# A change to a kernel

A Trainium2 kernel in raw Bass for eight cores. Each change is traced through the code before it is run; then its result is given, and at the end why.

## The inputs

From the reference program:

~~~python
D_MODEL = 1024
BATCH = 1
SEQ = 512
DEPTH = 1
MEM_LEN = 256
MEM_HEADS = 4
MEM_HEAD_DIM = D_MODEL // 8
RET_HEADS = 4
RET_QK_DIM = D_MODEL // 8
RET_V_DIM = D_MODEL // 4
RET_CHUNK = 128
ROPE_BASE = 10000.0
POOL_WINDOWS = (2, 4, 8, 16)
POOL_GROUP = D_MODEL // 8
POOL_WIDTH = POOL_GROUP * len(POOL_WINDOWS)
FFN_HIDDEN = 4 * D_MODEL
N_BRANCHES = 3
EPS = 1e-6
RET_QK_W = RET_HEADS * RET_QK_DIM
RET_V_W = RET_HEADS * RET_V_DIM
MEM_Q_W = MEM_HEADS * MEM_HEAD_DIM
COL_SIZES = (RET_QK_W, RET_QK_W, RET_V_W, RET_V_W, POOL_WIDTH, MEM_Q_W, N_BRANCHES * D_MODEL)
COL_SPLITS = tuple(int(s) for s in np.cumsum(COL_SIZES)[:-1])
IN_PROJ_W = int(sum(COL_SIZES))
kernel_name = "hybrid_retention_pool_memory_encoder"
_drawn_inputs = setup_inputs
def setup_inputs(seed: int = 0) -> dict:
    key = jax.random.key(seed)
    ks = jax.random.split(key, 20)
    f32 = jnp.float32
    def dense(k, shape, fan_in):
        return jax.random.normal(k, shape, f32) * (fan_in ** -0.5)
    base = 1.0 - 2.0 ** (-5.0 - jnp.arange(RET_HEADS, dtype=f32))
    base_logit = jnp.log(base) - jnp.log1p(-base)
    decay_logit = base_logit[None, None, :] + 0.05 * jax.random.normal(ks[3], (DEPTH, 2, RET_HEADS), f32)
    return {
        "x": jax.random.normal(ks[0], (BATCH, SEQ, D_MODEL), f32),
        "mem": jax.random.normal(ks[1], (BATCH, MEM_LEN, D_MODEL), f32),
        "w_in": dense(ks[2], (DEPTH, D_MODEL, IN_PROJ_W), D_MODEL),
        "ret_decay_logit": decay_logit,
        "w_ret_o": dense(ks[4], (DEPTH, RET_V_W, D_MODEL), RET_V_W),
        "w_pool_grp": dense(ks[5], (DEPTH, len(POOL_WINDOWS), POOL_GROUP, POOL_GROUP), POOL_GROUP),
        "pool_scale": 1.0 + 0.1 * jax.random.normal(ks[6], (DEPTH, POOL_WIDTH), f32),
        "w_pool_o": dense(ks[7], (DEPTH, POOL_WIDTH, D_MODEL), POOL_WIDTH),
        "w_mem_kv": dense(ks[8], (DEPTH, D_MODEL, 2 * MEM_Q_W), D_MODEL),
        "w_mem_o": dense(ks[9], (DEPTH, MEM_Q_W, D_MODEL), MEM_Q_W),
        "w_out": dense(ks[10], (DEPTH, D_MODEL, D_MODEL), D_MODEL),
        "w_ff1": dense(ks[11], (DEPTH, D_MODEL, FFN_HIDDEN), D_MODEL),
        "w_ff2": dense(ks[12], (DEPTH, FFN_HIDDEN, D_MODEL), FFN_HIDDEN),
        "norm1_g": 1.0 + 0.05 * jax.random.normal(ks[13], (DEPTH, D_MODEL), f32),
        "norm2_g": 1.0 + 0.05 * jax.random.normal(ks[14], (DEPTH, D_MODEL), f32),
        "mem_norm_g": 1.0 + 0.05 * jax.random.normal(ks[15], (D_MODEL,), f32),
        "final_norm_g": 1.0 + 0.05 * jax.random.normal(ks[16], (D_MODEL,), f32),
    }
def setup_inputs(seed=0):
    import zlib
    import numpy as np
    out = dict(_drawn_inputs(seed))
    spreads = {}
    factors = {'mem_norm_g': 8.0, 'pool_scale': 4.135, 'norm2_g': 3.112}
    for name, (base, spread) in spreads.items():
        noise = np.random.default_rng([zlib.crc32(name.encode()), seed]).standard_normal(out[name].shape)
        drawn = base * np.exp(spread * noise) if base else spread * noise
        out[name] = __import__('jax').numpy.asarray(drawn.astype(out[name].dtype))
    for name, factor in factors.items():
        out[name] = (out[name] * factor).astype(out[name].dtype)
    return out
~~~

## The kernel

This version passes the check below. Parts that the changes do not touch are left out, as marked.

~~~python
from contextlib import ExitStack
import numpy as np
import concourse.bass as bass
from concourse import mybir
FP32 = mybir.dt.float32
FP32R = mybir.dt.float32r
ALU = mybir.AluOpType
ACT = mybir.ActivationFunctionType
AX = mybir.AxisListType
CORES = 8
P = 128
D = 1024
S = 512
TOK = S // CORES
KD = D // P
TT = S // P
M = 256
MT = M // P
HEADS = 4
VD = 256
HALF = D // 2
POOL_WINDOWS = (2, 4, 8, 16)
HALO = max(POOL_WINDOWS) // 2
NEAR = TOK + 2 * HALO
OWN = slice(HALO, HALO + TOK)
HIDDEN = 4 * D
FF_GROUPS = HIDDEN // D
EPS = 1e-6
QK_SCALE = float(P) ** -0.5
BLOCK = 2048
RING = 10
CHUNKS = 3
KB = 1024
SBUF_BASE, SBUF_END = 16512, 229344
STAGES, BLOCKS = {}, 0
for _name, _count in (("k", 2), ("qm", 4), ("gate_r", 4), ("gate_p", 4), ("mk", 2), ("pool", 2), ("gate_m", 4),
                      ("g", 4), ("v", 4), ("o_pool", 2), ("mv", 2), ("o_ret", 4), ("o_mem", 2), ("out", 4),
                      ("ff1_0", 4), ("ff1_1", 4), ("ff1_2", 4), ("ff1_3", 4), ("ff2", 16)):
    STAGES[_name] = (BLOCKS, _count)
    BLOCKS += _count
BANK_USES = ([f"xt{t}{c}" for t in range(TT) for c in range(2)] + [f"k{i}" for i in range(HEADS)]
             + ["qm", "gate_r", "qmT"] + [f"mt{t}{c}" for t in range(MT) for c in range(2)] + ["gate_p"]
             + [f"mk{i}" for i in range(HEADS)] + ["sT0", "sT1", "pool", "ms", "gate_m", "g"]
             + [f"G{q}" for q in range(4)] + ["eT", "mix", "vx", "vy", "yT"] + [f"am{q}" for q in range(4)]
             + ["o_pool", "retT", "ax", "ay", "o_ret", "attT", "o_mem0", "o_mem1", "mrgT0", "out0", "mrgT1", "out1", "x1T0",
                "x1T1"]
             + ["ff1_0", "norm2", "ff1_1", "hidT0", "gain_f", "ff1_2", "hidT1", "ff1_3", "hidT2", "ff2", "hidT3",
                "norm_f"])
BANK_OF = {name: (n % 8, n // 8) for n, name in enumerate(BANK_USES)}
KEY_STAGES = ("k", "mk")
BY_BLOCKS = {"vx": "v", "vy": "v", "ax": "mv", "ay": "mv", "o_mem1": "o_mem", "out1": "out"}
KEY_BLOCKS = [n for stage in KEY_STAGES for n in range(STAGES[stage][0], sum(STAGES[stage]))]
def used_count(n):
    return n + 1 - sum(b <= n for b in KEY_BLOCKS)
def encoder_kernel(nc, x_rot, x_half, mem, stream, params, ident_d, cos_d, sin_d, dist_d, band_d, pair_d,
                   grp_d, gain_rows_d, sel_d, out):
    ctx = ExitStack()
    with ctx:
        top = [SBUF_BASE]
        def at(name, offset, width, dtype=FP32, parts=P):
            assert offset + 4 * width <= SBUF_END, name
            return nc.alloc_sbuf_tensor_at(name, [parts, width], dtype, offset=offset)
        def sb(name, width, dtype=FP32, parts=P):
            offset = -(-top[0] // 32) * 32
            top[0] = offset + 4 * width
            return at(name, offset, width, dtype, parts)
        def region(kb):
            here = [top[0]]
            top[0] += kb * KB
            end = top[0]
            def placed(name, width, dtype=FP32, parts=P):
                offset, here[0] = here[0], here[0] + 4 * width
                assert here[0] <= end, name
                return at(name, offset, width, dtype, parts)
            def again():
                here[0] = end - kb * KB
            return placed, again
        def sem(name):
            return ctx.enter_context(nc.semaphore(name))
        def tiles(t, width):
            return t[:, :].rearrange("p (k s) -> p k s", s=width)
        def r32(ap):
            return ap.bitcast(FP32)
        ring = [sb(f"ring{s}", BLOCK) for s in range(RING)]
        placed, again = region(16)
# ... lines 86 to 88 left out
        memT_hi, memT_lo = tiles(mr_hi, M), tiles(mr_lo, M)
        mem_hi, mem_lo = tiles(mr_hi, D), tiles(mr_lo, D)
        placed, again = region(32)
# ... lines 92 to 100 left out
        placed, again = region(8)
        mem_nat = tiles(placed("mem_nat", MT * D), D)
        again()
        amT = tiles(placed("amT", KD * 256), 256)
        placed, again = region(8)
        kT = tiles(placed("kT", HEADS * S), S)
        again()
        GT = tiles(placed("GT", KD * 256), 256)
        wk_hi, wk_lo = sb("wk_hi", CHUNKS * S, FP32R), sb("wk_lo", CHUNKS * S, FP32R)
        sT_hi, sT_lo = wk_hi[:, 0:2 * S], wk_lo[:, 0:2 * S]
        aT_hi, aT_lo = wk_hi[:, 2 * S:3 * S], wk_lo[:, 2 * S:3 * S]
        placed, again = region(26)
        cos, sin = placed("cos", S), placed("sin", S)
        dist, far, near = (placed(n, TT * TOK) for n in ("dist", "far", "near"))
        swapped = [placed(f"swapped{b}", S) for b in range(2)]
        k_cos, k_sin = placed("k_cos", S), [placed(f"k_sin{b}", S) for b in range(2)]
        mem_squares = placed("mem_squares", D)[:, :]
        qm_nat = placed("qm_nat", S)
        q_swap, q_cos, q_sin = (placed(n, HEADS * TOK) for n in ("q_swap", "q_cos", "q_sin"))
        again()
        pool_nat, expo, scores = placed("pool_nat", S), placed("expo", S), placed("scores", 2 * S)
        mixT, swish, o_nat, att_nat = placed("mixT", 256), placed("swish", S), placed("o_nat", S), placed("att_nat", 256)
        gain_rows, sel = placed("gain_rows", S, parts=2), placed("sel", P, parts=2)
        mkT = tiles(sb("mkT", HEADS * M), M)
        placed, again = region(4)
        junk = placed("square_junk", D)
        again()
        decay = placed("decay", TT * HEADS * TOK)
        hN = tiles(sb("h_near", KD * NEAR), NEAR)
        qT, mqT = sb("qT", HEADS * TOK), sb("mqT", HEADS * TOK)
# ... lines 131 to 134 left out
        g1, g_mem, g2 = (par[:, KD * j:KD * (j + 1)] for j in range(3))
# ... lines 136 to 140 left out
        row_max, row_sum, row_inv = tiny("row_max", 2), tiny("row_sum", 2), tiny("row_inv", 2)
# ... lines 142 to 145 left out
        bank = [ctx.enter_context(nc.psum_tensor(f"bank{b}", [P, S], FP32)) for b in range(8)]
        raw_in = [sem(f"raw_in{s}") for s in range(RING)]
        rows_in = [sem(f"rows_in{s}") for s in range(TT + MT)]
        params_in, ident_in, rope_in, dist_in = sem("params_in"), sem("ident_in"), sem("rope_in"), sem("dist_in")
        late_in, stored = sem("late_in"), sem("stored")
        tail_in, final_in = sem("tail_in"), sem("final_in")
        block_used, keys_done, mem_keys_done = sem("block_used"), sem("keys_done"), sem("mem_keys_done")
        chunk_rounded, chunks_split, chunk_used = sem("chunk_rounded"), sem("chunks_split"), sem("chunk_used")
        turned_rounded, rows_rounded, rows_split = sem("turned_rounded"), sem("rows_rounded"), sem("rows_split")
        scores_set, scores_rounded, rope_set = sem("scores_set"), sem("scores_rounded"), sem("rope_set")
        bank_full = [sem(f"bank_full{b}") for b in range(8)]
        bank_free = [sem(f"bank_free{b}") for b in range(8)]
        consts_set = sem("consts_set")
        squares_summed, msq_set, rms_set, normed = (sem(n) for n in ("squares_summed", "msq_set", "rms_set", "normed"))
        hT_ready, near_ready, memT_ready = sem("hT_ready"), sem("near_ready"), sem("memT_ready")
        logit_abs, logit_exp, log_decay_set, decay_set = (sem(n) for n in ("logit_abs", "logit_exp", "log_decay_set",
                                                                           "decay_set"))
        halves_swapped, sin_done, kT_ready = sem("halves_swapped"), sem("sin_done"), sem("kT_ready")
        qm_copied, q_swapped, q_sin_done, qT_ready = (sem(n) for n in ("qm_copied", "q_swapped", "q_sin_done",
                                                                       "qT_ready"))
        mkT_ready, sT_ready, GT_ready = sem("mkT_ready"), sem("sT_ready"), sem("GT_ready")
        max_set, expo_set, aT_ready, amT_ready = sem("max_set"), sem("expo_set"), sem("aT_ready"), sem("amT_ready")
        expo_rounded = sem("expo_rounded")
        pool_copied, mixT_ready, yT_ready = sem("pool_copied"), sem("mixT_ready"), sem("yT_ready")
        sig_set = sem("sig_set")
        var_set, rstd_set, o_ready, retT_ready = sem("var_set"), sem("rstd_set"), sem("o_ready"), sem("retT_ready")
        att_ready, attT_ready = sem("att_ready"), sem("attT_ready")
# ... lines 173 to 178 left out
        def psum(name):
            return bank[BANK_OF[name][0]]
        def free_sem(name):
            return bank_free[BANK_OF[name][0]]
        def full(name):
            stage = BY_BLOCKS.get(name, name)
            if stage in STAGES:
                first, count = STAGES[stage]
                return block_used, used_count(first + count - 1)
            if name[0] == "k":
                return keys_done, int(name[1]) + 1
            if name[:2] == "mk":
                return mem_keys_done, int(name[2]) + 1
            b = BANK_OF[name][0]
            counted = [u for u in BANK_USES if BANK_OF[u][0] == b and u not in STAGES and u not in BY_BLOCKS
                       and u[0] != "k" and u[:2] != "mk"]
            return bank_full[b], counted.index(name) + 1
        def by_gain(gain, k0, k1, width):
            return gain[:, k0:k1].unsqueeze(2).broadcast_to([P, k1 - k0, width])
        block = ctx.enter_context(nc.Block())
        @block.sync
        def _(sp):
            def load_blocks(stage):
                first, count = STAGES[stage]
                for n in range(first, first + count):
                    if n >= RING:
# ... lines 205 to 207 left out
                        else:
                            sp.wait_ge(block_used, used_count(old))
                    whole = D if n == BLOCKS - 1 else BLOCK
                    sp.dma_start(ring[n % RING][:, 0:whole], stream[n][:, 0:whole]).then_inc(raw_in[n % RING], 16)
# ... lines 212 to 223 left out
            for t in range(MT):
                sp.dma_start(mem_nat[:, t, :], mem[t * P:(t + 1) * P, :]).then_inc(rows_in[TT + t], 16)
            for dst, src in ((band[0:NEAR, :], band_d), (grp[:, :], grp_d), (pair[:, :], pair_d)):
                sp.dma_start(dst, src).then_inc(late_in, 16)
            for stage in list(STAGES)[2:]:
                if stage == "out":
                    sp.wait_ge(GT_ready, 4)
                    for dst, src in ((xh[:, :], x_half), (gain_rows[:, :], gain_rows_d), (sel[:, :], sel_d)):
                        sp.dma_start(dst, src).then_inc(final_in, 16)
# ... lines 233 to 238 left out
        LATE, FINAL = 3 * 16, 3 * 16
        def chunk_free(q):
            if q % KD == KD - 1:
                return keys_done, HEADS
            return chunk_used, q + 1 - q // KD
        @block.tensor
        def _(pe):
            def open_bank(name):
                b, uses = BANK_OF[name]
                if uses:
                    pe.wait_ge(bank_free[b], uses)
            def block_in(n):
                pe.wait_ge(raw_in[n % RING], 16 * (n // RING + 1))
                return ring[n % RING]
            def project(stage, lhs, blocks=None):
                first, count = STAGES[stage]
                dst = psum(stage)
                for b in range(count) if blocks is None else blocks:
                    if b == 0:
                        open_bank(stage)
                    w = block_in(first + b)
                    for kk in range(2):
                        k = 2 * b + kk
                        if first + b == BLOCKS - 1 and kk:
                            pe.wait_ge(tail_in, 16)
                        for half in range(2):
                            c = kk * D + half * HALF
                            last = pe.matmul(dst[half * TOK:(half + 1) * TOK, :], lhs(k), w[:, c:c + HALF],
                                             start=k == 0, stop=k == 2 * count - 1)
                    last.then_inc(block_used, 1)
# ... lines 269 to 285 left out
            def transpose_halves(name, src, first, tiles):
                open_bank(name)
                for c in range(tiles):
                    cols = slice((first + c) * P, (first + c + 1) * P)
                    last = pe.transpose(psum(name)[:, c * P:(c + 1) * P], src[:, cols], ident[:, :])
                last.then_inc(full(name)[0], 1)
            def halves_of(tile):
                return lambda j: tile[:, j * TOK:(j + 1) * TOK]
            def own(k):
                return hN[:, k, OWN]
            def three(dst, wh, wl, xh, xl, first, last):
                pe.matmul(dst, wh, xh, start=first, stop=False)
                pe.matmul(dst, wh, xl, start=False, stop=False)
                return pe.matmul(dst, wl, xh, start=False, stop=last)
            def keys(stage, x_hi, x_lo, width, done):
                for i in range(HEADS):
                    open_bank(f"{stage}{i}")
                for k in range(KD):
                    q = KEY_STAGES.index(stage) * KD + k
                    pe.wait_ge(chunks_split, q + 1)
                    for i in range(HEADS):
                        c = (q % CHUNKS) * S + i * P
                        last = three(psum(f"{stage}{i}")[:, 0:width], wk_hi[:, c:c + P], wk_lo[:, c:c + P],
                                     x_hi[:, k, :], x_lo[:, k, :], k == 0, k == KD - 1)
                        if k == KD - 1:
                            last.then_inc(done, 1)
                    if k < KD - 1:
                        last.then_inc(chunk_used, 1)
            def values(stage, uses, lhs, width):
# ... lines 315 to 318 left out
                for b in range(count):
                    w = block_in(first + b)
                    for kk in range(per):
                        k = b * per + kk
                        for i, half in ((0, 0), (0, 1), (1, 0), (1, 1)):
                            head = 2 * half + i
                            c = kk * HEADS * width + head * width
                            last = pe.matmul(psum(uses[i])[half * TOK:(half + 1) * TOK, 0:width], lhs(k, head),
                                             w[:, c:c + width], start=k == 0, stop=k == KD - 1)
                    last.then_inc(block_used, 1)
            def turn_rows(kind, t, rows, s):
                pe.wait_ge(normed, s + 1)
                for c in range(2):
                    name = f"{kind}{t}{c}"
                    open_bank(name)
                    for j in range(4):
                        f = (4 * c + j) * P
                        last = pe.transpose(psum(name)[:, j * P:(j + 1) * P], rows[:, t, f:f + P], ident[:, :])
                    last.then_inc(full(name)[0], 1)
# ... lines 338 to 344 left out
            project("gate_r", own)
            pe.wait_ge(qm_copied, 1)
            transpose_halves("qmT", qm_nat, 0, 4)
            for t in range(MT):
                turn_rows("mt", t, mem_nat, TT + t)
            project("gate_p", own)
            pe.wait_ge(memT_ready, 2 * MT)
            keys("mk", memT_hi, memT_lo, M, mem_keys_done)
            pe.wait_ge(kT_ready, HEADS)
            pe.wait_ge(qT_ready, 1)
            for jj in range(2):
                name = f"sT{jj}"
                open_bank(name)
                for j in (2 * jj, 2 * jj + 1):
                    for i in range(HEADS):
                        c = (j % 2) * 256 + i * TOK
                        last = pe.matmul(psum(name)[:, c:c + TOK], kT[:, i, j * P:(j + 1) * P],
                                         qT[:, i * TOK:(i + 1) * TOK], start=True, stop=True)
                last.then_inc(full(name)[0], 1)
            first, count = STAGES["pool"]
            open_bank("pool")
            for b in range(count):
                w = block_in(first + b)
                for kk in range(4):
                    k = 4 * b + kk
                    last = pe.matmul(psum("pool")[0:NEAR, :], hN[:, k, :], w[:, kk * S:(kk + 1) * S],
                                     start=k == 0, stop=k == KD - 1)
                last.then_inc(block_used, 1)
            pe.wait_ge(mkT_ready, HEADS)
            open_bank("ms")
            for i in range(2):
                for half in range(2):
                    head = 2 * half + i
                    last = pe.matmul(psum("ms")[half * TOK:(half + 1) * TOK, i * M:(i + 1) * M],
                                     mqT[:, head * TOK:(head + 1) * TOK], mkT[:, head, :], start=True, stop=True)
            last.then_inc(full("ms")[0], 1)
            project("gate_m", own)
            project("g", own)
            pe.wait_ge(rows_split, TT)
            pe.wait_ge(sT_ready, 2)
            for q in range(4):
                name = f"G{q}"
# ... lines 387 to 392 left out
                last.then_inc(full(name)[0], 1)
            pe.wait_ge(expo_set, 2)
            open_bank("eT")
            for mt in range(MT):
# ... lines 397 to 400 left out
            last.then_inc(full("eT")[0], 1)
            pe.wait_ge(pool_copied, 1)
            pe.wait_ge(late_in, LATE)
            open_bank("mix")
# ... lines 405 to 407 left out
            last.then_inc(full("mix")[0], 1)
            pe.wait_ge(GT_ready, 4)
            values("v", ("vx", "vy"), lambda k, head: GT[:, k, head * TOK:(head + 1) * TOK], VD)
            pe.wait_ge(mixT_ready, 1)
# ... lines 412 to 415 left out
            last.then_inc(full("yT")[0], 1)
            pe.wait_ge(rows_split, TT + MT)
            pe.wait_ge(aT_ready, 1)
            for q in range(4):
# ... lines 420 to 431 left out
            pe.wait_ge(amT_ready, 4)
            def am_head(k, head):
                c = (head % 2) * P + (head // 2) * TOK
                return amT[:, k, c:c + TOK]
# ... lines 436 to 442 left out
            def att_head(head):
                return attT[:, (head % 2) * P + (head // 2) * TOK:(head % 2) * P + (head // 2 + 1) * TOK]
            for part in range(2):
                project_part("o_mem", att_head, part)
            def turn_merged(part):
                pe.wait_ge(merged, part + 1)
                transpose_halves(f"mrgT{part}", sig["r"], 2 * part, 2)
# ... lines 450 to 467 left out
            def turn_hidden(g):
                pe.wait_ge(relu_set, g + 1)
                transpose_halves(f"hidT{g}", relu[g % 2], 0, 4)
# ... lines 471 to 483 left out
            def hidden(k):
                return halves_of(hidT[k // KD])(k % KD)
# ... lines 486 to 497 left out
        def _(act):
            def square_rows(s, rows):
                act.wait_ge(rows_in[s], 16)
                if s:
                    act.wait_ge(squares_summed, s)
                act.activation(junk[:, :], rows, ACT.Square, accum_out=ssq[:, s:s + 1]).then_inc(squares_summed, 1)
            def sigmoid(dst, name):
                act.wait_ge(*full(name))
                act.activation(dst[:, :], psum(name)[:, :], ACT.Sigmoid).then_inc(sig_set, 1)
            def round_turned(name, dst):
                act.wait_ge(*full(name))
                act.activation(dst, psum(name)[:, :].rearrange("p (k n) -> p k n", n=P), ACT.Copy)\
                    .then_inc(turned_rounded, 1)
            def round_x(t):
                for c in range(2):
                    round_turned(f"xt{t}{c}", hT_hi[:, 4 * c:4 * c + 4, t * P:(t + 1) * P])
            def round_chunk(q, gain):
                n, k = KEY_BLOCKS[q // 4], q % KD
                act.wait_ge(raw_in[n % RING], 16 * (n // RING + 1))
                if q >= CHUNKS:
                    act.wait_ge(*chunk_free(q - CHUNKS))
                act.activation(wk_hi[:, (q % CHUNKS) * S:(q % CHUNKS + 1) * S],
                               ring[n % RING][:, (q % 4) * S:(q % 4 + 1) * S], ACT.Copy, scale=gain[:, k:k + 1])\
                    .then_inc(chunk_rounded, 1)
            def round_rows(s, dst, src):
                act.wait_ge(normed, s + 1)
                act.activation(dst, src, ACT.Copy).then_inc(rows_rounded, 1)
            for t in range(TT):
                square_rows(t, x_nat[:, t, :])
# ... lines 527 to 539 left out
            act.wait_ge(rope_in, 32)
            act.activation(cos[half:P, :], cos[0:half, :], ACT.Copy).then_inc(rope_set, 1)
            act.activation(sin[0:half, :], sin[half:P, :], ACT.Copy, scale=-1.0).then_inc(rope_set, 1)
            for q in range(6, KD):
                round_chunk(q, g1)
            act.wait_ge(log_decay_set, 1)
            act.activation(decay[:, :], decay[:, :], ACT.Exp).then_inc(decay_set, 1)
            for i in range(HEADS):
# ... lines 548 to 551 left out
                act.activation(dst[0:half, :], src[half:P, :], ACT.Copy)
                act.activation(dst[half:P, :], src[0:half, :], ACT.Copy).then_inc(halves_swapped, 1)
            act.wait_ge(keys_done, HEADS)
            act.wait_ge(near_ready, 1)
            for t in range(TT):
                round_rows(t, row_hi[:, t, :], x_nat[:, t, :])
            act.wait_ge(*full("qm"))
            act.activation(qm_nat[:, :], psum("qm")[:, :], ACT.Copy).then_inc(qm_copied, 1)
            act.wait_ge(qm_copied, 1)
            act.sem_inc(free_sem("qm"), 1)
# ... lines 562 to 567 left out
            act.activation(mqT[:, :].rearrange("p (h n) -> p h n", n=TOK), turned[:, :, 1, :], ACT.Copy)\
                .then_inc(q_swapped, 1)
            act.wait_ge(rows_split, TT)
            for t in range(MT):
                for c in range(2):
                    round_turned(f"mt{t}{c}", memT_hi[:, 4 * c:4 * c + 4, t * P:(t + 1) * P])
            for q in range(KD, KD + CHUNKS):
                round_chunk(q, g_mem)
            sigmoid(sig["p"], "gate_p")
            for q in range(KD + CHUNKS, 2 * KD):
                round_chunk(q, g_mem)
            for i in range(HEADS):
                act.wait_ge(*full(f"mk{i}"))
                act.activation(mkT[:, i, :], psum(f"mk{i}")[:, 0:M], ACT.Copy).then_inc(mkT_ready, 1)
            for t in range(MT):
                round_rows(TT + t, mem_hi[:, t, :], mem_nat[:, t, :])
            for jj in range(2):
                act.wait_ge(scores_set, jj + 1)
                act.activation(sT_hi[:, jj * S:(jj + 1) * S], scores[:, jj * S:(jj + 1) * S], ACT.Copy)\
                    .then_inc(scores_rounded, 1)
            act.wait_ge(*full("pool"))
            act.activation(pool_nat[0:NEAR, :], psum("pool")[0:NEAR, :], ACT.Copy).then_inc(pool_copied, 1)
            act.wait_ge(max_set, 1)
            for i in range(2):
                act.activation(expo[:, i * M:(i + 1) * M], psum("ms")[:, i * M:(i + 1) * M], ACT.Exp,
                               bias=row_max[:, i:i + 1], scale=QK_SCALE,
                               accum_out=row_sum[:, i:i + 1]).then_inc(expo_set, 1)
            sigmoid(sig["m"], "gate_m")
            sigmoid(swish, "g")
            act.wait_ge(*full("eT"))
            act.activation(aT_hi, psum("eT")[:, :], ACT.Copy).then_inc(expo_rounded, 1)
            act.wait_ge(*full("mix"))
            act.activation(mixT[:, :], psum("mix")[:, 0:4 * TOK], ACT.Copy).then_inc(mixT_ready, 1)
            act.wait_ge(*full("retT"))
            act.activation(retT[:, :], psum("retT")[:, :], ACT.Copy).then_inc(retT_ready, 1)
            act.wait_ge(*full("attT"))
            act.activation(attT[:, :], psum("attT")[:, 0:256], ACT.Copy).then_inc(attT_ready, 1)
            for c in range(2):
                act.wait_ge(*full(f"mrgT{c}"))
# ... lines 607 to 610 left out
            def square_hidden(g):
                act.wait_ge(*full(f"hidT{g}"))
                act.activation(hidT[g][:, :], psum(f"hidT{g}")[:, :], ACT.Square).then_inc(hidT_ready, 1)
            square_hidden(0)
            act.wait_ge(*full("gain_f"))
            act.activation(gain_f[:, :], psum("gain_f")[:, :], ACT.Copy).then_inc(gain_set, 1)
            for g in range(1, FF_GROUPS):
                square_hidden(g)
# ... lines 619 to 626 left out
            act.wait_ge(x2_squared, 2)
            act.activation(y[:, HALF // 2:], x2g[:, HALF // 2:], ACT.Copy, scale=rms_f[:, 0:1]).then_inc(y_ready[1], 1)
        @block.vector
        def _(dve):
            steps = [0]
            def link(ins):
                ins.then_inc(vec_step, 1)
                steps[0] += 1
                dve.wait_ge(vec_step, steps[0])
            def mean_square(s):
                if s < TT:
                    dve.wait_ge(squares_summed, s + 1)
                dve.tensor_scalar(msq[:, s:s + 1], ssq[:, s:s + 1], 1.0 / D, EPS, ALU.mult, ALU.add)\
                    .then_inc(msq_set, 1)
            def norm_rows(s, rows):
                dve.wait_ge(rms_set, s + 1)
                dve.tensor_scalar(rows, rows, rms[:, s:s + 1], None, ALU.mult).then_inc(normed, 1)
            def gained(name, dst, gain, k0, k1, width):
                dve.wait_ge(*full(name))
                return dve.tensor_tensor(dst, psum(name)[:, 0:(k1 - k0) * width]
                                         .rearrange("p (k n) -> p k n", n=width),
                                         by_gain(gain, k0, k1, width), ALU.mult)
            def rest_of_turned(name, count, dst, hi):
                dve.wait_ge(turned_rounded, count)
                return dve.tensor_tensor(dst, psum(name)[:, :].rearrange("p (k n) -> p k n", n=P), r32(hi),
                                         ALU.subtract)
            def rest_of_x(t):
                for c in range(2):
                    name = f"xt{t}{c}"
                    tile = (slice(None), slice(4 * c, 4 * c + 4), slice(t * P, (t + 1) * P))
                    rest_of_turned(name, 2 * t + c + 1, hT_lo[tile], hT_hi[tile]).then_inc(free_sem(name), 1)
            def rest_of_chunk(q, gain):
                n, k, c = KEY_BLOCKS[q // 4], q % KD, slice((q % CHUNKS) * S, (q % CHUNKS + 1) * S)
                dve.wait_ge(chunk_rounded, q + 1)
                dve.scalar_tensor_tensor(out=wk_lo[:, c], in0=ring[n % RING][:, (q % 4) * S:(q % 4 + 1) * S],
                                         scalar=gain[:, k:k + 1], in1=r32(wk_hi[:, c]), op0=ALU.mult,
                                         op1=ALU.subtract).then_inc(chunks_split, 1)
            def rest_of_rows(s, dst, src, hi):
                dve.wait_ge(rows_rounded, s + 1)
                dve.tensor_tensor(dst, src, r32(hi), ALU.subtract).then_inc(rows_split, 1)
# ... lines 667 to 735 left out
            for t in range(TT):
                rest_of_rows(t, row_lo[:, t, :], x_nat[:, t, :], row_hi[:, t, :])
            dve.wait_ge(sig_set, 1)
            dve.sem_inc(free_sem("gate_r"), 1)
            dve.wait_ge(q_swapped, 1)
            turned = psum("qmT")[:, :].rearrange("p (h c n) -> p h c n", c=2, n=TOK)
            q_cos_h = q_cos[:, :].rearrange("p (h n) -> p h n", n=TOK)
# ... lines 743 to 751 left out
                        .then_inc(free_sem(f"mt{t}{c}"), 1)
            for t in range(MT):
                for c in range(2):
                    b, uses = BANK_OF[f"mt{t}{c}"]
                    dve.wait_ge(bank_free[b], uses + 1)
            dve.sem_inc(memT_ready, 2 * MT)
            for q in range(KD, 2 * KD):
                rest_of_chunk(q, g_mem)
            for t in range(MT):
                rest_of_rows(TT + t, mem_lo[:, t, :], mem_nat[:, t, :], mem_hi[:, t, :])
            dve.wait_ge(decay_set, 1)
            for jj in range(2):
                name = f"sT{jj}"
                dve.wait_ge(*full(name))
                dve.scalar_tensor_tensor(out=scores[:, jj * S:(jj + 1) * S], in0=psum(name)[:, :], scalar=QK_SCALE,
                                         in1=decay[:, jj * S:(jj + 1) * S], op0=ALU.mult, op1=ALU.mult)\
                    .then_inc(scores_set, 1)
            for jj in range(2):
                c = slice(jj * S, (jj + 1) * S)
                dve.wait_ge(scores_rounded, jj + 1)
                dve.tensor_tensor(sT_lo[:, c], scores[:, c], r32(sT_hi[:, c]), ALU.subtract).then_inc(sT_ready, 1)
            dve.wait_ge(sig_set, 2)
            dve.sem_inc(free_sem("gate_p"), 1)
            dve.wait_ge(mkT_ready, HEADS)
            for i in range(HEADS):
                dve.sem_inc(free_sem(f"mk{i}"), 1)
            dve.wait_ge(sT_ready, 2)
            for jj in range(2):
                dve.sem_inc(free_sem(f"sT{jj}"), 1)
            dve.wait_ge(pool_copied, 1)
            dve.sem_inc(free_sem("pool"), 1)
            dve.wait_ge(*full("ms"))
            link(dve.tensor_reduce(row_max[:, :], psum("ms")[:, :].rearrange("p (h m) -> p h m", m=M), AX.X, ALU.max))
            dve.tensor_scalar(row_max[:, :], row_max[:, :], -QK_SCALE, None, ALU.mult).then_inc(max_set, 1)
            dve.wait_ge(expo_set, 2)
            dve.sem_inc(free_sem("ms"), 1)
            dve.reciprocal(row_inv[:, :], row_sum[:, :])
            def pair_of_tiles(name, dst, q, gain, ready):
                gained(name, dst[:, 2 * q:2 * q + 2, :], gain, 2 * q, 2 * q + 2, 256).then_inc(ready, 1)
                dve.wait_ge(ready, q + 1)
                dve.sem_inc(free_sem(name), 1)
            dve.wait_ge(sig_set, 3)
            dve.sem_inc(free_sem("gate_m"), 1)
            dve.wait_ge(sig_set, 4)
            dve.tensor_tensor(swish[:, :], swish[:, :], psum("g")[:, :], ALU.mult).then_inc(free_sem("g"), 1)
            dve.wait_ge(free_sem("g"), BANK_OF["g"][1] + 1)
            for q in range(4):
                pair_of_tiles(f"G{q}", GT, q, g1, GT_ready)
            dve.wait_ge(expo_rounded, 1)
            dve.tensor_tensor(aT_lo, psum("eT")[:, :], r32(aT_hi), ALU.subtract).then_inc(aT_ready, 1)
            dve.wait_ge(aT_ready, 1)
            dve.sem_inc(free_sem("eT"), 1)
            dve.wait_ge(mixT_ready, 1)
            dve.sem_inc(free_sem("mix"), 1)
            dve.wait_ge(*full("vx"))
            for i, name in enumerate(("vx", "vy")):
                ins = dve.bn_stats(stats[:, 6 * i:6 * i + 6], psum(name)[:, 0:VD])
# ... lines 809 to 811 left out
            link(ins)
            dve.tensor_scalar(ret_var[:, :], moments[:, 1:4:2], EPS, None, ALU.add).then_inc(var_set, 1)
            for i, name in enumerate(("vx", "vy")):
                dve.scalar_tensor_tensor(out=o_nat[:, i * VD:(i + 1) * VD], in0=psum(name)[:, 0:VD],
                                         scalar=moments[:, 2 * i:2 * i + 1], in1=swish[:, i * VD:(i + 1) * VD],
                                         op0=ALU.subtract, op1=ALU.mult).then_inc(free_sem(name), 1)
            dve.wait_ge(free_sem("vy"), BANK_OF["vy"][1] + 1)
            dve.wait_ge(rstd_set, 1)
            for i in range(2):
# ... lines 821 to 829 left out
            dve.tensor_tensor(sig["p"][:, :], sig["p"][:, :], psum("o_pool")[:, :], ALU.mult)\
                .then_inc(free_sem("o_pool"), 1)
            dve.wait_ge(*full("ax"))
            for i, name in enumerate(("ax", "ay")):
                ins = dve.tensor_scalar(att_nat[:, i * P:(i + 1) * P], psum(name)[:, 0:P], row_inv[:, i:i + 1], None,
# ... lines 835 to 837 left out
            dve.sem_inc(free_sem("ax"), 1)
            dve.sem_inc(free_sem("ay"), 1)
# ... lines 840 to 868 left out
            def relu_group(g):
                name = f"ff1_{g}"
                dve.wait_ge(*full(name))
                if g >= 2:
                    dve.wait_ge(*full(f"hidT{g - 2}"))
                dve.tensor_scalar(relu[g % 2][:, :], psum(name)[:, :], 0.0, None, ALU.max).then_inc(relu_set, 1)
                dve.wait_ge(relu_set, g + 1)
                dve.sem_inc(free_sem(name), 1)
# ... lines 877 to 903 left out
        def _(pool):
            pool.memset(minus_half[:, :], -0.5).then_inc(consts_set, 1)
            pool.wait_ge(consts_set, 1)
            def inv_sqrt(dst, src, width):
                return pool.tensor_tensor(dst, src, minus_half[:, 0:width], ALU.pow)
            for t in range(TT):
                pool.wait_ge(msq_set, t + 1)
                inv_sqrt(rms[:, t:t + 1], msq[:, t:t + 1], 1).then_inc(rms_set, 1)
            for s in range(TT, TT + MT):
                pool.wait_ge(msq_set, s + 1)
                inv_sqrt(rms[:, s:s + 1], msq[:, s:s + 1], 1).then_inc(rms_set, 1)
            pool.wait_ge(rope_set, 2)
            for i in range(HEADS):
                pool.wait_ge(halves_swapped, i + 1)
                if i >= 2:
                    pool.wait_ge(kT_ready, i - 1)
                pool.tensor_tensor(k_sin[i % 2][:, :], swapped[i % 2][:, :], sin[:, :], ALU.mult).then_inc(sin_done, 1)
            pool.wait_ge(q_swapped, 1)
            pool.tensor_tensor(q_sin[:, :].rearrange("p (h n) -> p h n", n=TOK),
                               q_swap[:, :].rearrange("p (h n) -> p h n", n=TOK),
                               sin[:, OWN].unsqueeze(1).broadcast_to([P, HEADS, TOK]), ALU.mult)\
                .then_inc(q_sin_done, 1)
            pool.wait_ge(var_set, 1)
            inv_sqrt(ret_rstd[:, :], ret_var[:, :], 2).then_inc(rstd_set, 1)
            pool.wait_ge(ms_f_set, 1)
            inv_sqrt(rms_f[:, :], ms_f[:, :], 2).then_inc(rms_f_set, 1)
def rotated_rows(core):
    return (np.arange(S) + core * TOK - HALO) % S
# ... lines 932 to 956 left out
def blocks_of(w):
    k, cols = w.shape[0] // P, w.shape[1]
    per = BLOCK // cols
    return w.reshape(k // per, per, P, cols).transpose(0, 2, 1, 3).reshape(k // per, P, BLOCK)
def by_halves(w):
    return w.reshape(-1, 2, KD // 2, P, w.shape[1]).transpose(0, 2, 1, 3, 4).reshape(w.shape)
def weight_stream(w_in, w_ret_o, w_pool_o, w_mem_kv, w_mem_o, w_out, w_ff1, w_ff2):
    w = w_in[0]
    q, k, v, g = w[:, 0:512], w[:, 512:1024], w[:, 1024:2048], w[:, 2048:3072]
    pool, mq, gates = w[:, 3072:3584], w[:, 3584:4096], w[:, 4096:]
    parts = {"k": k, "qm": np.concatenate([q, mq], axis=1), "gate_r": gates[:, 0:D], "gate_p": gates[:, D:2 * D],
             "gate_m": gates[:, 2 * D:], "mk": w_mem_kv[0][:, 0:512], "mv": w_mem_kv[0][:, 512:], "pool": pool,
             "g": g, "v": v, "o_pool": w_pool_o[0], "o_mem": w_mem_o[0], "o_ret": by_halves(w_ret_o[0]),
             "out": by_halves(w_out[0]), "ff2": by_halves(w_ff2[0])}
    for j in range(FF_GROUPS):
        parts[f"ff1_{j}"] = by_halves(w_ff1[0][:, j * D:(j + 1) * D])
    return np.ascontiguousarray(np.concatenate([blocks_of(parts[s]) for s in STAGES]))
def kernel(x, mem, w_in, ret_decay_logit, w_ret_o, w_pool_grp, pool_scale, w_pool_o, w_mem_kv, w_mem_o, w_out,
           w_ff1, w_ff2, norm1_g, norm2_g, mem_norm_g, final_norm_g):
    from concourse.bass_utils import run_bass_kernel_spmd
    def by_tile(gain):
        return gain.reshape(-1, P).T
# ... lines 979 to 990 left out
    for core in range(CORES):
# ... lines 992 to 997 left out
    ap = {name: nc.dram_tensor(f"in_{name}", a.shape, FP32, kind="ExternalInput").ap()
          for name, a in in_maps[0].items()}
    out = nc.dram_tensor("out", (P, HALF), FP32, kind="ExternalOutput").ap()
# ... lines 1001 to 1008 left out
~~~

## The check

Each version is built for the chip and then run in the instruction-level simulator with its race detector on. The run must end, and the outputs must be finite and agree with the reference within bounds. A version can fail by a data race, a semaphore race, a deadlock, NaN or inf, wrong values, a read of memory that it has not written, or a refusal by the build. The simulator fills memory that was never written with NaN and refuses most reads of bytes that still belong to an earlier tile.

## Change 1, to the kernel above

~~~diff
--- before.py
+++ after.py
@@ -40,15 +40,15 @@
     BLOCKS += _count
 BANK_USES = ([f"xt{t}{c}" for t in range(TT) for c in range(2)] + [f"k{i}" for i in range(HEADS)]
              + ["qm", "gate_r", "qmT"] + [f"mt{t}{c}" for t in range(MT) for c in range(2)] + ["gate_p"]
-             + [f"mk{i}" for i in range(HEADS)] + ["sT0", "sT1", "pool", "ms", "gate_m", "g"]
+             + [f"tm{q}" for q in range(4)] + ["pool", "ms", "sT0", "sT1", "gate_m", "g"]
              + [f"G{q}" for q in range(4)] + ["eT", "mix", "vx", "vy", "yT"] + [f"am{q}" for q in range(4)]
              + ["o_pool", "retT", "ax", "ay", "o_ret", "attT", "o_mem0", "o_mem1", "mrgT0", "out0", "mrgT1", "out1", "x1T0",
                 "x1T1"]
              + ["ff1_0", "norm2", "ff1_1", "hidT0", "gain_f", "ff1_2", "hidT1", "ff1_3", "hidT2", "ff2", "hidT3",
                 "norm_f"])
 BANK_OF = {name: (n % 8, n // 8) for n, name in enumerate(BANK_USES)}
-KEY_STAGES = ("k", "mk")
-BY_BLOCKS = {"vx": "v", "vy": "v", "ax": "mv", "ay": "mv", "o_mem1": "o_mem", "out1": "out"}
+KEY_STAGES = ("k",)
+BY_BLOCKS = {"tm3": "mk", "vx": "v", "vy": "v", "ax": "mv", "ay": "mv", "o_mem1": "o_mem", "out1": "out"}
 KEY_BLOCKS = [n for stage in KEY_STAGES for n in range(STAGES[stage][0], sum(STAGES[stage]))]
 def used_count(n):
     return n + 1 - sum(b <= n for b in KEY_BLOCKS)
@@ -106,7 +106,10 @@
         kT = tiles(placed("kT", HEADS * S), S)
         again()
         GT = tiles(placed("GT", KD * 256), 256)
-        wk_hi, wk_lo = sb("wk_hi", CHUNKS * S, FP32R), sb("wk_lo", CHUNKS * S, FP32R)
+        placed, again = region(16)
+        wk_hi, wk_lo = placed("wk_hi", CHUNKS * S, FP32R), placed("wk_lo", CHUNKS * S, FP32R)
+        again()
+        tm_hi, tm_lo = (tiles(placed(n, KD * 256, FP32R), 256) for n in ("tm_hi", "tm_lo"))
         sT_hi, sT_lo = wk_hi[:, 0:2 * S], wk_lo[:, 0:2 * S]
         aT_hi, aT_lo = wk_hi[:, 2 * S:3 * S], wk_lo[:, 2 * S:3 * S]
         placed, again = region(26)
@@ -121,7 +124,6 @@
         pool_nat, expo, scores = placed("pool_nat", S), placed("expo", S), placed("scores", 2 * S)
         mixT, swish, o_nat, att_nat = placed("mixT", 256), placed("swish", S), placed("o_nat", S), placed("att_nat", 256)
         gain_rows, sel = placed("gain_rows", S, parts=2), placed("sel", P, parts=2)
-        mkT = tiles(sb("mkT", HEADS * M), M)
         placed, again = region(4)
         junk = placed("square_junk", D)
         again()
@@ -149,7 +151,7 @@
         params_in, ident_in, rope_in, dist_in = sem("params_in"), sem("ident_in"), sem("rope_in"), sem("dist_in")
         late_in, stored = sem("late_in"), sem("stored")
         tail_in, final_in = sem("tail_in"), sem("final_in")
-        block_used, keys_done, mem_keys_done = sem("block_used"), sem("keys_done"), sem("mem_keys_done")
+        block_used, keys_done, tm_rounded, tm_split = sem("block_used"), sem("keys_done"), sem("tm_rounded"), sem("tm_split")
         chunk_rounded, chunks_split, chunk_used = sem("chunk_rounded"), sem("chunks_split"), sem("chunk_used")
         turned_rounded, rows_rounded, rows_split = sem("turned_rounded"), sem("rows_rounded"), sem("rows_split")
         scores_set, scores_rounded, rope_set = sem("scores_set"), sem("scores_rounded"), sem("rope_set")
@@ -163,7 +165,7 @@
         halves_swapped, sin_done, kT_ready = sem("halves_swapped"), sem("sin_done"), sem("kT_ready")
         qm_copied, q_swapped, q_sin_done, qT_ready = (sem(n) for n in ("qm_copied", "q_swapped", "q_sin_done",
                                                                        "qT_ready"))
-        mkT_ready, sT_ready, GT_ready = sem("mkT_ready"), sem("sT_ready"), sem("GT_ready")
+        sT_ready, GT_ready = sem("sT_ready"), sem("GT_ready")
         max_set, expo_set, aT_ready, amT_ready = sem("max_set"), sem("expo_set"), sem("aT_ready"), sem("amT_ready")
         expo_rounded = sem("expo_rounded")
         pool_copied, mixT_ready, yT_ready = sem("pool_copied"), sem("mixT_ready"), sem("yT_ready")
@@ -187,11 +189,9 @@
                 return block_used, used_count(first + count - 1)
             if name[0] == "k":
                 return keys_done, int(name[1]) + 1
-            if name[:2] == "mk":
-                return mem_keys_done, int(name[2]) + 1
             b = BANK_OF[name][0]
             counted = [u for u in BANK_USES if BANK_OF[u][0] == b and u not in STAGES and u not in BY_BLOCKS
-                       and u[0] != "k" and u[:2] != "mk"]
+                       and u[0] != "k"]
             return bank_full[b], counted.index(name) + 1
         def by_gain(gain, k0, k1, width):
             return gain[:, k0:k1].unsqueeze(2).broadcast_to([P, k1 - k0, width])
@@ -348,8 +348,39 @@
             for t in range(MT):
                 turn_rows("mt", t, mem_nat, TT + t)
             project("gate_p", own)
+            first, count = STAGES["mk"]
+            for q in range(4):
+                open_bank(f"tm{q}")
+            pe.wait_ge(q_swapped, 1)
+            for b in range(count):
+                w = block_in(first + b)
+                for k in range(KD):
+                    for head in (2 * b, 2 * b + 1):
+                        c = (k % 2) * 256 + (head % 2) * P + (head // 2) * TOK
+                        last = pe.matmul(psum(f"tm{k // 2}")[:, c:c + TOK],
+                                         w[:, (head % 2) * D + k * P:(head % 2) * D + (k + 1) * P],
+                                         mqT[:, head * TOK:(head + 1) * TOK], start=True, stop=True)
+                    if b == count - 1 and k in (1, 3, 5):
+                        last.then_inc(full(f"tm{k // 2}")[0], 1)
+                last.then_inc(block_used, 1)
+            first, count = STAGES["pool"]
+            open_bank("pool")
+            for b in range(count):
+                w = block_in(first + b)
+                for kk in range(4):
+                    k = 4 * b + kk
+                    last = pe.matmul(psum("pool")[0:NEAR, :], hN[:, k, :], w[:, kk * S:(kk + 1) * S],
+                                     start=k == 0, stop=k == KD - 1)
+                last.then_inc(block_used, 1)
+            pe.wait_ge(tm_split, KD)
             pe.wait_ge(memT_ready, 2 * MT)
-            keys("mk", memT_hi, memT_lo, M, mem_keys_done)
+            open_bank("ms")
+            for i in range(2):
+                for k in range(KD):
+                    last = three(psum("ms")[:, i * M:(i + 1) * M], tm_hi[:, k, i * P:(i + 1) * P],
+                                 tm_lo[:, k, i * P:(i + 1) * P], memT_hi[:, k, :], memT_lo[:, k, :],
+                                 k == 0, k == KD - 1)
+            last.then_inc(full("ms")[0], 1)
             pe.wait_ge(kT_ready, HEADS)
             pe.wait_ge(qT_ready, 1)
             for jj in range(2):
@@ -361,23 +392,6 @@
                         last = pe.matmul(psum(name)[:, c:c + TOK], kT[:, i, j * P:(j + 1) * P],
                                          qT[:, i * TOK:(i + 1) * TOK], start=True, stop=True)
                 last.then_inc(full(name)[0], 1)
-            first, count = STAGES["pool"]
-            open_bank("pool")
-            for b in range(count):
-                w = block_in(first + b)
-                for kk in range(4):
-                    k = 4 * b + kk
-                    last = pe.matmul(psum("pool")[0:NEAR, :], hN[:, k, :], w[:, kk * S:(kk + 1) * S],
-                                     start=k == 0, stop=k == KD - 1)
-                last.then_inc(block_used, 1)
-            pe.wait_ge(mkT_ready, HEADS)
-            open_bank("ms")
-            for i in range(2):
-                for half in range(2):
-                    head = 2 * half + i
-                    last = pe.matmul(psum("ms")[half * TOK:(half + 1) * TOK, i * M:(i + 1) * M],
-                                     mqT[:, head * TOK:(head + 1) * TOK], mkT[:, head, :], start=True, stop=True)
-            last.then_inc(full("ms")[0], 1)
             project("gate_m", own)
             project("g", own)
             pe.wait_ge(rows_split, TT)
@@ -571,20 +585,12 @@
             for t in range(MT):
                 for c in range(2):
                     round_turned(f"mt{t}{c}", memT_hi[:, 4 * c:4 * c + 4, t * P:(t + 1) * P])
-            for q in range(KD, KD + CHUNKS):
-                round_chunk(q, g_mem)
             sigmoid(sig["p"], "gate_p")
-            for q in range(KD + CHUNKS, 2 * KD):
-                round_chunk(q, g_mem)
-            for i in range(HEADS):
-                act.wait_ge(*full(f"mk{i}"))
-                act.activation(mkT[:, i, :], psum(f"mk{i}")[:, 0:M], ACT.Copy).then_inc(mkT_ready, 1)
-            for t in range(MT):
-                round_rows(TT + t, mem_hi[:, t, :], mem_nat[:, t, :])
-            for jj in range(2):
-                act.wait_ge(scores_set, jj + 1)
-                act.activation(sT_hi[:, jj * S:(jj + 1) * S], scores[:, jj * S:(jj + 1) * S], ACT.Copy)\
-                    .then_inc(scores_rounded, 1)
+            for k in range(KD):
+                if k % 2 == 0:
+                    act.wait_ge(*full(f"tm{k // 2}"))
+                act.activation(tm_hi[:, k, :], psum(f"tm{k // 2}")[:, (k % 2) * 256:(k % 2 + 1) * 256], ACT.Copy,
+                               scale=g_mem[:, k:k + 1]).then_inc(tm_rounded, 1)
             act.wait_ge(*full("pool"))
             act.activation(pool_nat[0:NEAR, :], psum("pool")[0:NEAR, :], ACT.Copy).then_inc(pool_copied, 1)
             act.wait_ge(max_set, 1)
@@ -592,6 +598,12 @@
                 act.activation(expo[:, i * M:(i + 1) * M], psum("ms")[:, i * M:(i + 1) * M], ACT.Exp,
                                bias=row_max[:, i:i + 1], scale=QK_SCALE,
                                accum_out=row_sum[:, i:i + 1]).then_inc(expo_set, 1)
+            for t in range(MT):
+                round_rows(TT + t, mem_hi[:, t, :], mem_nat[:, t, :])
+            for jj in range(2):
+                act.wait_ge(scores_set, jj + 1)
+                act.activation(sT_hi[:, jj * S:(jj + 1) * S], scores[:, jj * S:(jj + 1) * S], ACT.Copy)\
+                    .then_inc(scores_rounded, 1)
             sigmoid(sig["m"], "gate_m")
             sigmoid(swish, "g")
             act.wait_ge(*full("eT"))
@@ -755,8 +767,25 @@
                     b, uses = BANK_OF[f"mt{t}{c}"]
                     dve.wait_ge(bank_free[b], uses + 1)
             dve.sem_inc(memT_ready, 2 * MT)
-            for q in range(KD, 2 * KD):
-                rest_of_chunk(q, g_mem)
+            dve.wait_ge(sig_set, 2)
+            dve.sem_inc(free_sem("gate_p"), 1)
+            for k in range(KD):
+                name = f"tm{k // 2}"
+                dve.wait_ge(tm_rounded, k + 1)
+                dve.scalar_tensor_tensor(out=tm_lo[:, k, :], in0=psum(name)[:, (k % 2) * 256:(k % 2 + 1) * 256],
+                                         scalar=g_mem[:, k:k + 1], in1=r32(tm_hi[:, k, :]), op0=ALU.mult,
+                                         op1=ALU.subtract).then_inc(tm_split, 1)
+            dve.wait_ge(tm_split, KD)
+            for q in range(4):
+                dve.sem_inc(free_sem(f"tm{q}"), 1)
+            dve.wait_ge(pool_copied, 1)
+            dve.sem_inc(free_sem("pool"), 1)
+            dve.wait_ge(*full("ms"))
+            link(dve.tensor_reduce(row_max[:, :], psum("ms")[:, :].rearrange("p (h m) -> p h m", m=M), AX.X, ALU.max))
+            dve.tensor_scalar(row_max[:, :], row_max[:, :], -QK_SCALE, None, ALU.mult).then_inc(max_set, 1)
+            dve.wait_ge(expo_set, 2)
+            dve.sem_inc(free_sem("ms"), 1)
+            dve.reciprocal(row_inv[:, :], row_sum[:, :])
             for t in range(MT):
                 rest_of_rows(TT + t, mem_lo[:, t, :], mem_nat[:, t, :], mem_hi[:, t, :])
             dve.wait_ge(decay_set, 1)
@@ -770,22 +799,9 @@
                 c = slice(jj * S, (jj + 1) * S)
                 dve.wait_ge(scores_rounded, jj + 1)
                 dve.tensor_tensor(sT_lo[:, c], scores[:, c], r32(sT_hi[:, c]), ALU.subtract).then_inc(sT_ready, 1)
-            dve.wait_ge(sig_set, 2)
-            dve.sem_inc(free_sem("gate_p"), 1)
-            dve.wait_ge(mkT_ready, HEADS)
-            for i in range(HEADS):
-                dve.sem_inc(free_sem(f"mk{i}"), 1)
             dve.wait_ge(sT_ready, 2)
             for jj in range(2):
                 dve.sem_inc(free_sem(f"sT{jj}"), 1)
-            dve.wait_ge(pool_copied, 1)
-            dve.sem_inc(free_sem("pool"), 1)
-            dve.wait_ge(*full("ms"))
-            link(dve.tensor_reduce(row_max[:, :], psum("ms")[:, :].rearrange("p (h m) -> p h m", m=M), AX.X, ALU.max))
-            dve.tensor_scalar(row_max[:, :], row_max[:, :], -QK_SCALE, None, ALU.mult).then_inc(max_set, 1)
-            dve.wait_ge(expo_set, 2)
-            dve.sem_inc(free_sem("ms"), 1)
-            dve.reciprocal(row_inv[:, :], row_sum[:, :])
             def pair_of_tiles(name, dst, q, gain, ready):
                 gained(name, dst[:, 2 * q:2 * q + 2, :], gain, 2 * q, 2 * q + 2, 256).then_inc(ready, 1)
                 dve.wait_ge(ready, q + 1)
@@ -964,8 +980,9 @@
     w = w_in[0]
     q, k, v, g = w[:, 0:512], w[:, 512:1024], w[:, 1024:2048], w[:, 2048:3072]
     pool, mq, gates = w[:, 3072:3584], w[:, 3584:4096], w[:, 4096:]
+    mk = w_mem_kv[0][:, 0:512].reshape(D, HEADS, P).transpose(1, 2, 0).reshape(HEADS * P, D)
     parts = {"k": k, "qm": np.concatenate([q, mq], axis=1), "gate_r": gates[:, 0:D], "gate_p": gates[:, D:2 * D],
-             "gate_m": gates[:, 2 * D:], "mk": w_mem_kv[0][:, 0:512], "mv": w_mem_kv[0][:, 512:], "pool": pool,
+             "gate_m": gates[:, 2 * D:], "mk": mk, "mv": w_mem_kv[0][:, 512:], "pool": pool,
              "g": g, "v": v, "o_pool": w_pool_o[0], "o_mem": w_mem_o[0], "o_ret": by_halves(w_ret_o[0]),
              "out": by_halves(w_out[0]), "ff2": by_halves(w_ff2[0])}
     for j in range(FF_GROUPS):
~~~

### Trace

1. The diff, in order.
- `BANK_USES`: `mk0..3,sT0,sT1,pool,ms` becomes `tm0..3,pool,ms,sT0,sT1`.
- `KEY_STAGES` drops `mk`; `BY_BLOCKS` gains `tm3`.
- SBUF: a 16 KiB region holds `wk_hi/wk_lo`, then `tm_hi/tm_lo` over them; `mkT` goes.
- Semaphores: `mem_keys_done` and `mkT_ready` go; `tm_rounded` and `tm_split` come. `full` loses its mk case.
- PE: `keys("mk")` becomes tm matmuls; pool and ms move before sT.
- ACT: mk chunks and `mkT` copies go; tm rounding comes; `mem_hi` and `sT_hi` follow the exp.
- DVE: tm remainders; the softmax block moves before `mem_lo` and the scores.
- Host: the mk weights are transposed per head.

2. Banks. xt 0-7, k 8-11, qm 12, gate_r 13, qmT 14, mt 15-18, gate_p 19, tm 20-23, pool 24, ms 25, sT 26-27, gate_m 28, g 29. So tm0..tm3 sit in banks 4..7 at use 2, pool in bank 0, ms in 1, sT0 in 2, sT1 in 3, all four at use 3. Eight names replace eight, so later places do not move. tm needs qm, gate_r, qmT and mt00 freed; pool, ms and sT0 need mt01, mt10 and mt11; sT1 needs gate_p, freed by DVE after `dve.wait_ge(sig_set, 2)`. All come before the tm work on DVE.

3. Counts. `KEY_BLOCKS` is now [0, 1]. mk is blocks 14-15, so `used_count(15)` = 14 = 4 qm + 4 gate_r + 4 gate_p + 2 mk increments. For pool `used_count(17)` = 16, and PE runs pool straight after mk. `full("tm0")` gives `bank_full[4]`, 2 (xt20, then tm0); tm2 gives `bank_full[6]`, 3 (xt30, qmT, tm2). PE increments these on k = 1, 3, 5 of b = 1, and `block_used` on k = 7. The counts agree. Part of `load_blocks` is left out; its printed else branch waits on `block_used`, which mk now increments.

4. Space. wk took 2 × 6144 = 12288 bytes; the region takes 16384, +4096. `mkT` took 1024 × 4 = 4096. The net is zero, and `tm_hi` + `tm_lo` = 2 × 8192 fills the region exactly.

5. Does tm overwrite chunks still in use? ACT passed `act.wait_ge(keys_done, HEADS)` before; DVE writes `tm_lo` only after `tm_rounded`, which comes later on ACT. At the other end, `sT_hi` covers bytes 0-4095 of `tm_hi`, and `sT_lo` (6144-10239) spans both tm tiles. ACT reaches it after `max_set`, which DVE raises after `full("ms")`, when PE has read tm. The late `aT` writes come after that too.

6. Algebra and layout. The host makes rows (head, d) and columns D; `blocks_of` has per = 2, so block b carries heads 2b and 2b+1 at offset `(head % 2) * D`. With lhsT [d, 128 model columns] and rhs mqT [d, 64], the output is [128, 64] at `(k%2)*256 + (head%2)*128 + (head//2)*64`. ms takes columns `i*P:(i+1)*P`, so its output rows are half*64 + token for head 2*half + i, the old layout. g_mem scales model rows, the contraction index. At k = 7, head 3 lands at 256+128+64 = 448..511, inside the bank. Values hold.

7. Written bits. Every tm matmul is a one-matmul group; the Trainium skill's PSUM page states that first_mm clears bits, not data, so earlier heads stay. In ms the i = 0 group ends after 24 matmuls before i = 1 starts.

8. First reads. mqT: PE waits `q_swapped` 1, attached to the mqT write itself. Lines 562-567 are left out, so a further increment there is not visible; Pool and DVE also use threshold 1. memT is covered by `memT_ready`, 4. `mem_hi/mem_lo` overlay memT: ACT writes after `max_set`, DVE after `rows_rounded`, both after ms.

9. Moved writes in the 26 KiB region. `pool_nat` lies on `cos`, and the `qT_ready` wait no longer precedes pool on PE. Can ACT overwrite cos while DVE still reads it? `open_bank("pool")` needs `bank_free[0]` at 3, whose third increment is on DVE's mt01 remainder, behind the cos work on that FIFO engine. That closes it. `expo` on `sin` follows `max_set`, again behind DVE's q work. `scores` still follows `decay_set`.

10. Cycle search. ACT: tm, pool, exp, rows, scores. PE: tm, pool, ms, sT. DVE: tm, max, wait exp, rows, scores. Each wait is met by an earlier item; ms needs `tm_split` 8, which needs only tm0..3 full. The removed mk and `mkT_ready` waits guarded buffers that no longer exist, or reads replaced by `full("ms")`.

11. The tm handoff on PSUM. ACT waits only `if k % 2 == 0`. Its k = 0 reads `psum("tm0")` columns 0-255 and raises `tm_rounded` to 1; k = 1 then reads columns 256-511 of that same bank 4 with no wait. DVE at k = 0 passes `dve.wait_ge(tm_rounded, 1)` and reads columns 0-255 of bank 4. Does anything order DVE's k = 0 and ACT's k = 1? ACT never waits on `tm_split`; DVE waits for 1, not 2. Both are released by the same event, so they overlap. The same happens in tm1 (k = 2 against 3), tm2, and tm3 (6 against 7), over all 128 partitions.

12. Do two reads count? The Trainium skill's PSUM page says that two engines on one bank and quadrant at once raise a collision, with ScalarE reads against VectorE reads included and disjoint columns no defence. Printed older handoffs such as these finish ACT's reads of a bank first: `dve.wait_ge(q_swapped, 1)` before DVE touches qmT, and `turned_rounded` for a whole bank. The new loop hands over half a bank.

13. Operands. `tm_hi` and `tm_lo` are FP32R written by ACT and DVE; DVE's remainder has one PSUM input and an SBUF in1. Both are legal.

14. Weighing: layout, counts, aliasing and waits all close, and no cycle appears. The one open place is the unordered ACT and DVE reading of each tm bank, present on every schedule. Whether the detector reports two reads as a bank conflict is the remaining doubt; if it does, tm0 is met first. The forecast leans to a PSUM bank conflict.

Verdict before the run: it fails with a data race (chance of passing: 44 in 100).

### Result

The version failed with a data race.

~~~text
PsumBankConflict: PSUM bank conflict (core 0): DVE READ(bank4) and the earlier Activation READ(bank4) both use PSUM bank 4, partitions 0-31, and nothing orders them: the earlier instruction is Activation instruction #48 and engine DVE is only synchronized with Activation instructions through #47.
Prior Instruction I-1404 : ACT Activation out=[dt.float32r@tm_hi_80_set+256:[[2048, 128], [1, 256]]] in=[dt.float32@bank4_set+256:[[512, 128], [1, 256]], 0, dt.float32@params_119_set+9:[[36, 128], [1, 1]], 0] func=ActivationFunctionType.Copy  update:S[tm_rounded]++1
Current Instruction I-1656 : DVE TensorScalarPtr out=[dt.float32r@tm_lo_81_set:[[2048, 128], [1, 256]]] in=[dt.float32@bank4_set:[[512, 128], [1, 256]], dt.float32@params_119_set+8:[[36, 128], [1, 1]], dt.float32@tm_hi_80_set:[[2048, 128], [1, 256]]] op0=AluOpType.mult reverse0=False op1=AluOpType.subtract reverse1=False apply_transpose=False is_tensor_scalar_addr=False is_scalar_tensor_tensor=True is_tensor_tensor_scan=False negate_second_output=False  update:S[tm_split]++1
~~~

## Trying a fix

Steps 11 and 12 found it. Activation #48, reading `bank4_set+256` with gain `params_119_set+9`, is k = 1; DVE's read of `bank4_set` with gain +8 is k = 0, synchronized only through #47. DVE must wait for both roundings of each tm pair.

~~~diff
--- before.py
+++ after.py
@@ -772,5 +772,5 @@
             for k in range(KD):
                 name = f"tm{k // 2}"
-                dve.wait_ge(tm_rounded, k + 1)
+                dve.wait_ge(tm_rounded, k + 2 - k % 2)
                 dve.scalar_tensor_tensor(out=tm_lo[:, k, :], in0=psum(name)[:, (k % 2) * 256:(k % 2 + 1) * 256],
                                          scalar=g_mem[:, k:k + 1], in1=r32(tm_hi[:, k, :]), op0=ALU.mult,
~~~

The thresholds become 2, 2, 4, 4, 6, 6, 8, 8, so DVE enters a tm bank only after both ACT reads of it. `tm_rounded` reaches 8, and ACT's tm loop never waits on `tm_split`, so no cycle arises. No buffer or space total moves. The later ms, gate and eT handoffs already wait for whole-bank reads. What remains is a fault hidden behind this one, perhaps in the moved overlays or in left-out lines. Chance of passing: 88 in 100.

The patched version passed the check.

The run confirms that thresholds 2, 2, 4, 4, 6, 6, 8, 8 cure the fault and that the check finds no second one; the patched version was not run on a chip. It gives up the overlap of DVE's even-k remainder with ACT's odd-k read. The cause says "DVE must wait for both roundings"; ACT could instead wait on `tm_split` before each odd k.

## Why change 1 failed

The rule comes from the message and from the Trainium skill's PSUM page: two engines may not use one bank and quadrant at once, two reads of disjoint columns included. Before the change only ACT read the mk banks, and DVE merely freed them after `dve.wait_ge(mkT_ready, HEADS)`.

A chip can be harmed: the page reports error 1004 and wrong data for colliding readers when accesses overlap. This kernel on a chip: not run.

The trace in hindsight. The trace's forecast was right. Steps 11 and 12 decided it, and both hold. The result settles step 14's doubt: the detector does report two reads.

Recounted: `used_count(15)` = 16 - 2 = 14, `used_count(17)` = 16, tm in banks 4 to 7, and 2 × 8192 = 16384 bytes fills the region.

Steps 3 and 8 touched left-out lines, in `load_blocks` and around `q_swapped`, and said so. Step 9 also relies on unprinted DVE lines: the `cos` work, and the instruction that carries the printed `.then_inc(free_sem(f"mt{t}{c}"), 1)`, its third increment of `bank_free[0]`. The patched version's pass supports these in the simulator only.

To carry over. When one engine hands a PSUM bank to another in pieces, check that a wait, in one direction or the other, orders every two accesses that the engines make to the same bank and 32-partition quadrant, reads included, and not only those to the columns handed over.
